# A change to a kernel

A Trainium2 kernel in raw Bass. Each change is traced through the code before it is run; then its result is given, and at the end why.

## The inputs

From the reference program:

~~~python
D_MODEL = 1024
BATCH = 1
SEQ = 512
DEPTH = 1
PLE_DIM = 256
HEAD_DIM = 64
A_Q_HEADS = 8
A_KV_HEADS = 2
A_GROUP = A_Q_HEADS // A_KV_HEADS
A_WINDOW = 128
B_HEADS = 8
B_PATTERNS = ((128, 1), (512, 4), (2048, 16))
N_HEADS_TOTAL = A_Q_HEADS + B_HEADS
A_Q = A_Q_HEADS * HEAD_DIM
A_KV = A_KV_HEADS * HEAD_DIM
B_W = B_HEADS * HEAD_DIM
D_IN = A_Q + 2 * A_KV + 3 * B_W
D_MIX = A_Q + B_W
D_FF = 2816
NUM_BUCKETS = 32
MAX_DISTANCE = 2048
BLOCK = 128
EPS = 1e-6
NEG_INF = -1e30
DEPTH_2 = 2
CTX_LEN = 256
GRID_W = 64
FOURIER_WIDTH = D_MODEL // 4
N_FOURIER_HEADS = 4
FOURIER_HEAD_DIM = FOURIER_WIDTH // N_FOURIER_HEADS
V_HEAD_DIM = 64
QK_NOPE_DIM = 64
QK_ROPE_DIM = 32
QK_HEAD_DIM = QK_NOPE_DIM + QK_ROPE_DIM
N_MLA_HEADS = (D_MODEL - FOURIER_WIDTH) // V_HEAD_DIM
MLA_WIDTH = N_MLA_HEADS * V_HEAD_DIM
Q_LORA_RANK = 384
KV_LORA_RANK = 128
MIX_WIDTH = FOURIER_WIDTH + MLA_WIDTH
IN_PROJ_WIDTH = FOURIER_WIDTH + Q_LORA_RANK + KV_LORA_RANK + QK_ROPE_DIM
def setup_inputs(seed=0):
    out = dict(first_inputs(seed))
    for name, value in second_inputs(seed + 1).items():
        if name != "x":
            out[name + "_2"] = value
    return out
def setup_inputs(seed=0):
    import zlib
    import numpy as np
    out = dict(_drawn_inputs(seed))
    spreads = {}
    factors = {'sinks': 8.0,
     'ffn2_pre_g': 2.878,
     'ffn2_post_g': 4.119,
     'ple_pre_g': 5.462,
     'ctx_2': 7.904,
     'c_ctx_2': 2.847,
     'b_ada_2': 3.662,
     'g_mix_2': 8.0,
     'b_fourier_2': 8.0,
     'g_q_a_2': 8.0,
     'w_q_b_2': 3.04,
     'g_kv_a_2': 8.0,
     'g_ffn_2': 8.0,
     'b_dw_2': 8.0,
     'g_final_2': 2.829}
    for name, (base, spread) in spreads.items():
        noise = np.random.default_rng([zlib.crc32(name.encode()), seed]).standard_normal(out[name].shape)
        drawn = base * np.exp(spread * noise) if base else spread * noise
        out[name] = __import__('jax').numpy.asarray(drawn.astype(out[name].dtype))
    for name, factor in factors.items():
        out[name] = (out[name] * factor).astype(out[name].dtype)
    return out
~~~

## The kernel

This version passes the check below. Parts that the changes do not touch are left out, as marked.

~~~python
from contextlib import ExitStack
import math
import numpy as np
import concourse.bass as bass
from concourse import mybir
F32 = mybir.dt.float32
F32R = mybir.dt.float32r
ALU = mybir.AluOpType
ACT = mybir.ActivationFunctionType
AX_X = mybir.AxisListType.X
P = 128
D = 1024
KD = D // P
TL, TC = 512, 256
# ... lines 15 to 18 left out
HL = 4
BODY = 4
HD = 64
# ... lines 22 to 25 left out
MLA_H, NOPE, ROPE = 12, 64, 32
# ... lines 27 to 82 left out
    def __init__(self, sem, primed=0):
        self.sem, self.n, self.primed = sem, primed, primed
    def span(self, units):
        s = Span(self.sem, self.n)
        self.n += units
        return s
class Span:
    def __init__(self, sem, base):
        self.sem, self.base = sem, base
    def on(self, k):
        v = self.base + k + 1
        return self.sem, max(v, 0) if isinstance(v, int) else v
# ... lines 95 to 104 left out
def build(nc, d):
    ctx = ExitStack()
    with ctx:
# ... lines 108 to 117 left out
        KB = 1024
# ... lines 119 to 137 left out
        XN = place["next"]
        xnh = sb("xnh", [P, KD, TL], F32R)
        xnl = sb("xnl", [P, KD, TL], F32R)
        HM = place["next"]
# ... lines 142 to 185 left out
        k2 = sb("k2", [96, MLA_H, TL + TC], at=HM + 24 * KB)
        v2 = sb("v2", [P, 6, MLA_H * HD], at=HM + 60 * KB)
# ... lines 188 to 201 left out
        cnh = sb("cnh", [P, 4, TL], F32R, at=XN + 4 * KB)
        cnl = sb("cnl", [P, 4, TL], F32R, at=XN + 20 * KB)
        yout = sb("yout", [P, KD, TL], at=XN)
        ps = ctx.enter_context(nc.psum_tensor("ps", [P, 8, TL], F32))
# ... lines 206 to 240 left out
        hi_done, lo_done, used = r["slab_hi"].span(0), r["slab_lo"].span(0), r["slab_used"].span(0)
# ... lines 242 to 244 left out
        def load(e, s0, i):
            e.wait_ge(*lo_done.on(s0 + BODY * i - RAW))
# ... lines 247 to 249 left out
        def split_hi(e, s0, i=0):
            if isinstance(i, int) and s0 + BODY * i >= count["slabs"]:
                return
            e.wait_ge(raw_full[s0 % RAW], 16 * (s0 // RAW + 1) + 16 * (BODY // RAW) * i)
            e.wait_ge(*used.on(s0 + BODY * i - HL))
            n = width(s0, i)
            e.activation(whi[:, s0 % HL, 0:n], raw[:, s0 % RAW, 0:n], ACT.Copy).then_inc(hi_done.sem, 1)
        def split_lo(e, s0, i=0):
            if isinstance(i, int) and s0 + BODY * i >= count["slabs"]:
                return
            e.wait_ge(*hi_done.on(s0 + BODY * i))
            n = width(s0, i)
            e.tensor_tensor(wlo[:, s0 % HL, 0:n], raw[:, s0 % RAW, 0:n], whi[:, s0 % HL, 0:n].bitcast(F32),
                            ALU.subtract).then_inc(lo_done.sem, 1)
        def slab(s0):
            return whi[:, s0 % HL, :], wlo[:, s0 % HL, :]
        def ring_act(e, base, n, evac=lambda j, i: None):
            def step(j, i):
                e.wait_ge(*used.on(base + BODY * i + j))
# ... lines 269 to 271 left out
        def ring_dve(e, base, n, evac=lambda j, i: None):
            def step(j, i):
                e.wait_ge(*used.on(base + BODY * i + j))
# ... lines 275 to 277 left out
        def ring_pe(e, base, n, mms):
            def step(j, i):
                e.wait_ge(*lo_done.on(base + BODY * i + j))
                mms(j, i, *slab(base + j)).then_inc(used.sem, 1)
            units(e, n, BODY, step)
        def mm3(e, out, a, b, start, stop):
            e.matmul(out, a[0], b[0], start=start, stop=False, skip_group_check=True)
            e.matmul(out, a[0], b[1], start=False, stop=False, skip_group_check=True)
            return e.matmul(out, a[1], b[0], start=False, stop=stop, skip_group_check=True)
        def blk(pair, b, n=P):
            return tuple(w[:, b * n:(b + 1) * n] for w in pair)
        def dense(e, out, w, acts, T, kb=KD, wait_k=None):
# ... lines 290 to 309 left out
        class Setup:
# ... lines 311 to 351 left out
            def act_tables(self, e):
                e.wait_ge(*self.mm.on(0))
                e.activation(tab[:], ps[:, 4:8, 0:NTAB // 2], ACT.Copy, scale=8.0).then_inc(self.tsb.sem, 1)
# ... lines 355 to 362 left out
            def pe(self, e):
                e.wait_ge(*self.const.on(3))
# ... lines 365 to 387 left out
        class Norm:
# ... lines 389 to 407 left out
            def pe_stats(self, e, first=0, last=None):
                for n in range(first, self.n if last is None else last):
                    e.wait_ge(*self.sq.on(n))
                    e.matmul(ps[:, self.bank, 0:self.T], ones[:], self.t["sq"][:, n % 4, 0:self.T], start=n == 0,
                             stop=n == self.n - 1, skip_group_check=True).then_inc(self.ss.sem, 1)
# ... lines 413 to 420 left out
            def act_scaled(self, e, first=0, last=None):
                for at in range(first, self.n if last is None else last):
                    n = self.order[at]
                    self.ready(e, n)
                    e.activation(self.outs[0][:, n, :], self.srcs[n], ACT.Copy, scale=self.gain(n)).then_inc(self.hi.sem, 1)
# ... lines 426 to 439 left out
            def dve_tiles(self, e, first=0, last=None):
                last = self.n if last is None else last
# ... lines 442 to 462 left out
        class Modulation:
# ... lines 464 to 479 left out
            def act(self, e, a, slot):
                for v, (done, p_) in enumerate(((self.prod, prod[:]), (self.prod_d, ada[:, slot, :]))):
                    e.wait_ge(*done.on(a))
                    e.activation(p_, p_, ACT.Copy, accum_out=mod[:, self.l, bass.ds(a, 1), v]).then_inc(self.acc.sem, 1)
# ... lines 484 to 498 left out
            def on(self, n):
                sp, k = self.units[n]
                return sp.on(k)
        class PreNorm:
            def __init__(self, stream, ready, gain, shift, post=None, host=None, whole=False, late=False,
# ... lines 504 to 506 left out
                self.norm = Norm([xs[:, n, 0:T] for n in range(KD)], ready, T, D,
                                 t or (nt_r2 if late else pn_ffn if whole else nt), gain, shift, (xnh, xnl),
                                 bank=bank, order=post.order if late and post else None)
# ... lines 510 to 528 left out
            def pe(self, e):
                if self.late:
                    return
                if self.stats:
                    self.norm.pe_stats(e)
                    keep_busy(e, 5, 6)
                if not self.tiles:
                    e.wait_ge(*self.host.out.on(KD - 1))
# ... lines 537 to 560 left out
            def pe(self, e):
                self.norm.pe_stats(e, self.sums)
                keep_busy(e, 6, 6)
# ... lines 564 to 582 left out
        class GateUp:
# ... lines 584 to 593 left out
            def pe(self, e):
                T, acts = self.T, (xnh, xnl)
                def mms(j, i, hi, lo):
                    if j % 2 == 0:
                        e.wait_ge(*self.h.on(2 * i + j // 2 - 2))
                    if self.pre.late:
                        if j == 0 and isinstance(i, int):
                            return dense_and_sums(e, ps[:, j, :], (hi, lo), self.pre)
                        mm = dense(e, ps[:, j, :], (hi, lo), acts, T)
                        return mm
                    mm = dense(e, ps[:, j, 0:T], (hi, lo), acts, T,
                               wait_k=(lambda k: e.wait_ge(*self.xn.on(k))) if j == 0 else None)
                    return mm
                if self.pre.late:
                    def first(j, i):
                        e.wait_ge(*lo_done.on(self.base + BODY * i + j))
                        mms(j, i, *slab(self.base + j)).then_inc(used.sem, 1)
                        if j == 0 and isinstance(i, int):
                            self.pre.norm.pe_stats(e, KD - 1)
                        if self is ffn1.gu and j == BODY - 1 and isinstance(i, int):
                            setup.pe_tables(e)
                    return units(e, 2 * KF, BODY, first, 1)
                ring_pe(e, self.base, 2 * KF, mms)
            def act(self, e):
                T = self.T
                def hid(m, q):
                    e.wait_ge(*self.h.on(m))
                    e.activation(hmh[:, bass.ds(m, 1), 0:T].rearrange("p a t -> p (a t)"), hbuf[:, q, 0:T],
                                 ACT.Copy).then_inc(self.h_hi.sem, 1)
# ... lines 623 to 645 left out
                def step(j, i):
                    e.wait_ge(*used.on(self.base + BODY * i + j))
# ... lines 648 to 658 left out
            def dve(self, e):
# ... lines 660 to 684 left out
                def step(j, i):
                    q, m = j // 2, 2 * i + j // 2
                    e.wait_ge(*used.on(self.base + BODY * i + j))
# ... lines 688 to 712 left out
        class Down:
# ... lines 714 to 731 left out
            def bank(self, n):
# ... lines 733 to 737 left out
            def pe(self, e):
                T = self.T
                def step(hf, b, j, i, k):
                    e.wait_ge(*lo_done.on(b + BODY * i + j))
                    if hf == 0:
                        e.wait_ge(*self.gu.h_lo.on(2 * k + 1))
                    if self is ffn1.down and hf == 0 and isinstance(k, int) and k == 0:
                        e.wait_ge(*setup.tsb.on(0))
                    w = slab(b + j)
                    for kk in range(2):
                        act = tuple(h[:, bass.ds(2 * k + kk, 1), 0:T].rearrange("p a t -> p (a t)") for h in (hmh, hml))
                        for n in range(4):
                            mm = mm3(e, ps[:, self.bank(4 * hf + n), 0:T], blk(w, kk * 4 + n), act,
                                     isinstance(k, int) and k == 0 and kk == 0, True)
                    mm.then_inc(used.sem, 1)
                    if self.guest is not None and hf == 1 and isinstance(k, int):
                        if k == 1:
                            e.wait_ge(*self.out.on(0))
                            self.guest.pe_stats(e, 0, 4)
                        elif k == 2:
                            self.guest.pe_stats(e, 4)
                self.halves(e, step)
            def act(self, e):
                def step(hf, b, j, i, k):
                    e.wait_ge(*used.on(b + BODY * i + j))
                    split_hi(e, b + j + HL, i)
                    if self.gate is None and hf == 1 and isinstance(k, int) and k == 0:
                        for n in range(4):
                            e.activation(fsb[:, n, :], ps[:, self.bank(n), :], ACT.Copy).then_inc(self.fsb.sem, 1)
# ... lines 767 to 779 left out
            def update(self, e, hf):
                xs, T = self.stream
                for n in range(4 * hf, 4 * hf + 4):
                    e.scalar_tensor_tensor(out=xs[:, n, 0:T], in0=ps[:, self.bank(n), 0:T], scalar=self.gate(n),
                                           in1=xs[:, n, 0:T], op0=ALU.mult, op1=ALU.add).then_inc(self.out.sem, 1)
            def dve(self, e):
                def step(hf, b, j, i, k):
                    e.wait_ge(*used.on(b + BODY * i + j))
# ... lines 788 to 790 left out
                    split_lo(e, b + j + HL, i)
# ... lines 792 to 801 left out
        class Ffn:
            def __init__(self, l, pre_gain, post_gain, ready, post, order=tuple(range(KD))):
# ... lines 804 to 806 left out
                def f_ready(e, n):
                    if n < 4:
                        e.wait_ge(*down.fsb.on(n))
                    else:
                        e.wait_ge(*used.on(down.base + 2 * Down.SH - 1))
                srcs = [fsb[:, n, :] if n < 4 else ps[:, n - 4, :] for n in range(KD)]
                self.post = down.post = PostNorm(srcs, f_ready, pn_ffn, lambda n: col(post_gain, n), True, 4, order)
            def pe(self, e):
                self.pre.pe(e)
                self.gu.pe(e)
                self.down.pe(e)
                self.post.pe(e)
# ... lines 819 to 821 left out
                self.down.act(e)
                self.post.act(e)
            def dve(self, e):
                self.pre.dve(e)
                self.gu.dve(e)
                self.down.dve(e)
                self.post.dve(e)
            def pool(self, e):
                self.gu.pool(e)
        class Attention:
            def __init__(self, heads, tt, tiles, q, k, v, qst, p, pt, mix, dk, scale, ready, q0=0, kslot=None,
                         key0=0, vt0=0, mix0=0, dsplit=0, q_ready=None):
                self.heads, self.tt, self.tiles, self.q, self.k, self.v, self.qst_buf, self.p, self.pt, self.mix = heads, tt, tiles, q, k, v, qst, p, pt, mix
                self.dk, self.scale, self.ready, self.q0, self.kslot, self.key0, self.vt0, self.mix0, self.dsplit = dk, scale, ready, q0, kslot, key0, vt0, mix0, dsplit
                self.U, self.q_ready = 2 * tt, q_ready
                n = heads * tt
                self.S, self.mx, self.negm, self.exp, self.rinv, self.PT, self.pv = (
                    r[name].span(n) for name in ("S", "mx", "negm", "exp", "rinv", "PT", "pv"))
                self.cp_a, self.cp_d = r["cp_a"].span(n), r["cp_d"].span(n if dsplit else 0)
                self.qst, self.o = r["qst"].span(heads), r["o"].span(heads)
            def unit(self, u):
                h, qt = divmod(u, self.tt)
                return h, h % 2, qt, u % self.U
            def cols_of(self, qt):
                t = self.tiles(qt)
                return t[0] * P, len(t) * P
            def s_ap(self, j, lo, n):
                return ps[:, 2 * (j % 2):2 * (j % 2) + 2, :].rearrange("p a t -> p (a t)")[:, lo:lo + n]
            def pool(self, e):
                self.q_ready(e)
# ... lines 852 to 857 left out
            def scores(self, e, u):
# ... lines 859 to 863 left out
                for lo in range(0, n, 512):
                    m = min(512, n - lo)
                    at = self.key0 + c0 + lo
# ... lines 867 to 870 left out
            def turn(self, e, u):
# ... lines 872 to 874 left out
                if self.dsplit:
# ... lines 876 to 881 left out
            def values(self, e, u):
                h, par, qt, j = self.unit(u)
                e.wait_ge(*self.cp_a.on(u))
                if self.dsplit:
                    e.wait_ge(*self.cp_d.on(u))
                if qt == 0:
                    e.wait_ge(*self.o.on(h - 2))
                ts = self.tiles(qt)
                at = self.kslot(h) * HD
                for i_, t in enumerate(ts):
                    mm = e.matmul(ps[:, 6 + par, qt * HD:(qt + 1) * HD], self.pt[:, j % 2, i_ * P:(i_ + 1) * P],
                                  self.v[:, self.vt0 + t, at:at + HD], start=(i_ == 0), stop=(i_ == len(ts) - 1),
                                  skip_group_check=True)
                mm.then_inc(self.pv.sem, 1)
            def pe(self, e):
                if self.tt < 4:
                    keep_busy(e, 5, 7)
                self.ready(e)
                n = self.heads * self.tt
                for u in range(n + 3):
                    if u < n:
                        self.scores(e, u)
                    if 2 <= u < n + 2:
                        self.turn(e, u - 2)
                    if u >= 3:
                        self.values(e, u - 3)
# ... lines 908 to 916 left out
            def copy_first(self, e, u):
                h, par, qt, j = self.unit(u)
                e.wait_ge(*self.PT.on(u))
                e.tensor_copy(self.pt[:, j % 2, 0:self.dsplit], ps[:, 4, 0:self.dsplit]).then_inc(self.cp_d.sem, 1)
# ... lines 921 to 926 left out
            def finish(self, e, u):
# ... lines 928 to 933 left out
                at = h * HD + self.mix0
                e.tensor_tensor(self.mix[:, 0:self.tt, at:at + HD],
                                ps[:, 6 + par, 0:self.tt * HD].rearrange("p (t c) -> p t c", c=HD),
                                rinv[:, j0:j0 + self.tt].unsqueeze(2).broadcast_to([P, self.tt, HD]),
                                ALU.mult).then_inc(self.o.sem, 1)
            def dve(self, e):
                n = self.heads * self.tt
                for u in range(n + 4):
                    if u < n:
                        self.row_max(e, u)
                    if 2 <= u < n + 2:
                        if self.dsplit:
# ... lines 946 to 949 left out
            def copy_rest(self, e, u):
# ... lines 951 to 953 left out
                n -= self.dsplit
                e.activation(self.pt[:, j % 2, self.dsplit:self.dsplit + n], ps[:, 5 if self.dsplit else 4, 0:n],
                             ACT.Copy).then_inc(self.cp_a.sem, 1)
# ... lines 957 to 970 left out
        class MixTurn:
# ... lines 972 to 975 left out
            def pe(self, e):
                self.ready(e)
                for c in range(self.n):
                    if c >= 4:
                        e.wait_ge(*self.out.on(c - 4))
                    for t in range(self.tt):
                        mm = e.transpose(ps[:, c % 4, t * P:(t + 1) * P], self.mix[:, t, c * P:(c + 1) * P], ident[:])
                    mm.then_inc(self.mm.sem, 1)
            def act(self, e):
                T = self.tt * P
                for c in range(self.n):
                    e.wait_ge(*self.mm.on(c))
                    e.activation(self.outs[0][:, c, 0:T], ps[:, c % 4, 0:T], ACT.Copy).then_inc(self.hi.sem, 1)
# ... lines 989 to 994 left out
        class Mixer1:
            EARLY, N, H, STEPS = 5, len(IN1), 16, 18
            BANKS = ((7,), (5,), (2,), (7,), (5,), (2,), (5,), (7,), (2, 5), (2, 5), (7, 5), (7, 5), (7,), (5,), (7,), (7,),
# ... lines 998 to 1037 left out
            def s_ap(self, h, qt):
                _, n = self.keys(h, qt)
                bank, at = (qt // 2, 256 * (qt % 2)) if h < 8 else ((1, 384), (2, 0), (1, 0), (0, 0))[qt]
# ... lines 1041 to 1044 left out
            def st(self, what, h, qt):
# ... lines 1046 to 1051 left out
            def project(self, e, s):
                kind, j = IN1[s]
                banks = self.BANKS[s]
                e.wait_ge(*lo_done.on(self.base + s))
# ... lines 1056 to 1070 left out
                mm.then_inc(used.sem, 1)
            def turn_va(self, e):
# ... lines 1073 to 1076 left out
                mm.then_inc(self.vt.sem, 1)
# ... lines 1078 to 1116 left out
            def values(self, e, h):
# ... lines 1118 to 1128 left out
                for kt in (range(4) if b_head else (0, 2, 1, 3)):
# ... lines 1130 to 1136 left out
                    p_ = tuple(self.pt(h, lo, at[kt], n) for lo in range(2))
# ... lines 1138 to 1140 left out
            def pe(self, e):
                for s in range(self.EARLY):
                    self.project(e, s)
                self.turn_va(e)
                self.scores(e, 0)
                for k in range(self.STEPS):
                    if k >= 2:
                        self.values(e, k - 2)
                    if 0 <= k - 1 < self.H:
                        self.turn(e, k - 1)
                    if k + 1 < self.H:
                        self.scores(e, k + 1)
                    if self.EARLY + k < self.N:
                        self.project(e, self.EARLY + k)
            def v_pair(self, t, hf):
                return t[:, 384 + 384 * hf:768 + 384 * hf].rearrange("p (g s c) -> p g s c", s=3, c=HD)[:, :, 0:3:2, :]
            def act_in(self, e, s):
                kind, j = IN1[s]
                e.wait_ge(*used.on(self.base + s))
                bank = self.BANKS[s][0]
# ... lines 1161 to 1171 left out
                elif kind == "va":
                    e.activation(vt1[:], ps[:, bank, :], ACT.Identity, bias=col("b_in", 13)).then_inc(self.in_hi.sem, 1)
                elif j % 2 == 1:
                    for t in range(4):
                        src = ps[:, self.BANKS[s][t // 2], 256 * (t % 2):256 * (t % 2) + 256]
                        e.activation(self.v_pair(vh[:, t, :], j // 2), src.rearrange("p (g s c) -> p g s c", s=2, c=HD),
                                     ACT.Copy).then_inc(self.in_hi.sem, 1)
# ... lines 1179 to 1183 left out
            def act(self, e):
# ... lines 1185 to 1189 left out
                e.wait_ge(*self.vt.on(0))
                for dup in range(2):
                    e.activation(self.va_at(vh, dup), self.va_src(), ACT.Copy).then_inc(self.va_hi.sem, 1)
# ... lines 1193 to 1203 left out
            def exponents(self, e, h):
                if h < 8:
                    e.wait_ge(*self.snk.on(h))
                for u, qt, _ in self.order(h):
                    _, n = self.keys(h, qt)
                    at = self.p_at(h, qt)
                    p_ = sp[h % 2][:, at:at + n + int(h < 8)]
                    e.wait_ge(*self.cmb.on(u))
                    e.activation(p_, p_, ACT.Exp, bias=self.st(0, h, qt), scale=-1.0,
                                 accum_out=self.st(1, h, qt)).then_inc(self.exp.sem, 1)
# ... lines 1214 to 1227 left out
            def dve_in(self, e, s):
                kind, j = IN1[s]
                e.wait_ge(*used.on(self.base + s))
                bank, hi0 = self.BANKS[s][0], self.hi0[s]
# ... lines 1232 to 1254 left out
            def combine(self, e, h):
# ... lines 1256 to 1258 left out
                for u, qt, bank_done in self.order(h):
# ... lines 1260 to 1262 left out
                    e.tensor_tensor_reduce(out=sp[h % 2][:, at:at + n], in0=self.s_ap(h, qt), in1=strip[h % 2][:, g0:g0 + n],
                                           scale=-0.125, scalar=negs[:, h:h + 1], op0=ALU.add, op1=ALU.min,
                                           accum_out=self.st(0, h, qt)).then_inc(self.cmb.sem, 1)
# ... lines 1266 to 1301 left out
            def pool(self, e):
# ... lines 1303 to 1307 left out
                e.wait_ge(*self.vt.on(0))
# ... lines 1309 to 1311 left out
                for h in range(self.H):
                    e.wait_ge(*self.rinv.on(h))
                    for qt in range(4):
                        _, n = self.keys(h, qt)
                        p_ = sp[h % 2][:, self.p_at(h, qt):self.p_at(h, qt) + n]
                        e.tensor_scalar(p_, p_, stat[:, 2, h % 2, qt:qt + 1], None, ALU.mult).then_inc(self.scl.sem, 1)
                    if h + 2 < 8:
                        self.sink_columns(e, h + 2)
        class OutProj:
# ... lines 1321 to 1325 left out
            def pe(self, e):
                self.ready(e)
                def mms(j, i, hi, lo):
                    k = BODY * i + j
                    e.wait_ge(*self.out.on(k - 4))
                    return dense(e, ps[:, j, 0:self.T], (hi, lo), self.acts, self.T)
                if self.post is not None:
                    for n in range(KD):
                        e.wait_ge(*lo_done.on(self.base + n))
                        mms(n % 4, n // 4, *slab(self.base + n)).then_inc(used.sem, 1)
                        if n >= 1:
                            self.post.norm.pe_stats(e, n - 1, n)
                    return
                if self.guest is None:
                    return ring_pe(e, self.base, KD, mms)
                for h in range(2):
                    ring_pe(e, self.base + 4 * h, 4, lambda j, i, hi, lo: mms(j, h, hi, lo))
                    self.guest.pe_stats(e, 4 * h, 4 * h + 4)
                keep_busy(e, 6, 6)
            def act(self, e):
# ... lines 1346 to 1352 left out
                for n in range(KD):
                    e.wait_ge(*used.on(self.base + n))
# ... lines 1355 to 1370 left out
        class Embed:
# ... lines 1372 to 1378 left out
            def pe(self, e):
                for n in range(KD):
                    e.wait_ge(*lo_done.on(self.base + n))
                    if n >= 4:
                        e.wait_ge(*self.gs.on(n - 4))
                    if n == 0:
                        dense_and_sums(e, ps[:, 0, :], slab(self.base), self.pre).then_inc(used.sem, 1)
                        self.pre.norm.pe_stats(e, KD - 1)
                    else:
                        dense(e, ps[:, n % 4, :], slab(self.base + n), (xnh, xnl), TL).then_inc(used.sem, 1)
                    if n == 3:
                        self.guest.pe_stats(e, 0, 4)
                    if n == 5:
                        self.guest.pe_stats(e, 4)
                e.wait_ge(*self.p_lo.on(0))
                for s in range(2):
                    e.wait_ge(*lo_done.on(self.base + KD + s))
                    for n in range(4):
                        e.wait_ge(*self.gs.on(4 + n))
                        if s:
                            e.wait_ge(*self.y.on(n))
                        for k in range(2):
                            mm = mm3(e, ps[:, n, :], blk(slab(self.base + KD + s), 2 * n + k), (ph[:, k, :], pl[:, k, :]),
                                     k == 0, k == 1)
                        mm.then_inc(self.e.sem if n < 3 else used.sem, 1)
            def act(self, e):
# ... lines 1405 to 1408 left out
                for n in range(KD):
# ... lines 1410 to 1412 left out
                    if n == 3:
                        e.wait_ge(s_pload, 16)
                        e.activation(ph[:], p_raw[:], ACT.Copy).then_inc(self.p_hi.sem, 1)
# ... lines 1416 to 1424 left out
            def dve(self, e):
                e.wait_ge(*self.pre.norm.rs.on(0))
                for n in range(KD):
                    e.wait_ge(*used.on(self.base + n))
# ... lines 1429 to 1435 left out
                for s in range(2):
                    self.guest.dve_tiles(e, 4 * s, 4 * s + 4)
                    for n in range(4):
                        if n < 3:
                            e.wait_ge(*self.e.on(3 * s + n))
                        else:
                            e.wait_ge(*used.on(self.base + KD + s))
# ... lines 1443 to 1447 left out
        class LatentIn:
# ... lines 1449 to 1459 left out
            def pe(self, e):
                T, acts = self.T, (xnh, xnl)
                by_k = lambda kb: e.wait_ge(*self.xn.on(kb))
                if self.side is not None:
                    e.wait_ge(*emb.y.on(5))
                for k in range(self.first, 7):
                    s = self.base + k - self.first
                    e.wait_ge(*lo_done.on(s))
# ... lines 1468 to 1480 left out
                    mm.then_inc(used.sem, 1)
# ... lines 1482 to 1484 left out
            def act(self, e):
# ... lines 1486 to 1488 left out
                for k in range(self.first, 7):
                    s = self.base + k - self.first
                    e.wait_ge(*used.on(s))
                    if k == 1:
                        for t in range(self.tt):
                            e.activation(finh[:, t, :], ps[:, t, 0:256], ACT.Copy).then_inc(self.fin_hi.sem, 1)
                    if 2 <= k < 6:
                        e.activation(cq[:, k - 2, 0:T], ps[:, (5, 6, 7, 4)[k - 2], 0:T], ACT.Copy).then_inc(self.cq.sem, 1)
# ... lines 1497 to 1501 left out
            def dve(self, e):
                T = self.T
                for k in range(self.first, 7):
                    s = self.base + k - self.first
                    e.wait_ge(*used.on(s))
# ... lines 1507 to 1522 left out
            def act_spread(self, e):
                e.wait_ge(*self.kr.on(0))
                src = k2[64:96, 0:1, self.key0:self.key0 + self.T].broadcast_to([32, MLA_H - 1, self.T])
                e.dma_start(k2[64:96, 1:MLA_H, self.key0:self.key0 + self.T], src).then_inc(s_krope, 16)
        def rotary(e, out, bank, slot, T, rot):
            e.tensor_tensor(rt2[64:96, slot, 0:T], ps[96:128, bank, 0:T], rope[96:128, 0:T], ALU.mult).then_inc(rot.sem, 1)
            e.tensor_tensor(out, ps[64:96, bank, 0:T], rope[64:96, 0:T], ALU.mult).then_inc(rot.sem, 1)
# ... lines 1530 to 1532 left out
        class Fourier:
# ... lines 1534 to 1541 left out
            def pe(self, e):
# ... lines 1543 to 1545 left out
                for s in range(self.nd):
                    e.wait_ge(*lo_done.on(self.base + s))
# ... lines 1548 to 1553 left out
                    mm.then_inc(used.sem, 1)
# ... lines 1555 to 1558 left out
                e.wait_ge(*lo_done.on(s))
# ... lines 1560 to 1573 left out
                mm.then_inc(used.sem, 1)
            def act(self, e):
# ... lines 1576 to 1578 left out
                for s in range(self.nd):
                    e.wait_ge(*used.on(self.base + s))
                    split_hi(e, self.base + s + HL)
                self.inp.act_spread(e)
                for c in range(4):
                    e.activation(pqh[:, c, 0:T], ps[:, c, 0:T], ACT.Copy).then_inc(self.pq_hi.sem, 1)
# ... lines 1585 to 1587 left out
                for c in range(2):
                    e.activation(fh[:, c, 0:T], ps[:, 5 + c, 0:T], ACT.Copy).then_inc(self.f_hi.sem, 1)
                self.nq.act_hi(e)
                self.nkv.act_hi(e)
                e.wait_ge(*used.on(self.base + self.nd))
# ... lines 1593 to 1596 left out
            def dve(self, e):
                T = self.T
                for s in range(self.nd):
                    e.wait_ge(*used.on(self.base + s))
                    split_lo(e, self.base + s + HL)
# ... lines 1602 to 1618 left out
                split_lo(e, self.base + self.nd + HL)
        class NormOnly:
# ... lines 1621 to 1626 left out
            def pe(self, e):
                self.norm.pe_stats(e)
# ... lines 1629 to 1631 left out
        class QProj:
            def __init__(self, T, norm, rotate, four):
                self.T, self.norm, self.rotate, self.four = T, norm, rotate, four
                self.base = take("slabs", MLA_H // 2)
                narrow.update(range(self.base, self.base + MLA_H // 2))
                self.a = r["ev_a"].span(MLA_H)
                self.v = r["q_add"].span(MLA_H if rotate else 0)
                self.rot = r["rot"].span(2 * MLA_H if rotate else 0)
            def pe(self, e):
                T = self.T
                keep_busy(e, 3, 2)
                e.wait_ge(*self.norm.out.on(2))
                e.wait_ge(*self.four.four.on(1))
                for s in range(MLA_H // 2):
                    e.wait_ge(*lo_done.on(self.base + s))
                    for hh in range(2):
                        h = 2 * s + hh
                        if h >= 4:
                            e.wait_ge(*self.a.on(h - 4))
                            if self.rotate:
                                e.wait_ge(*self.rot.on(2 * (h - 4) + 1))
                        for k in range(3):
                            mm = mm3(e, ps[:, h % 4, 0:T], blk(slab(self.base + s), 3 * hh + k),
                                     (cnh[:, k, 0:T], cnl[:, k, 0:T]), k == 0, k == 2)
                    mm.then_inc(used.sem, 1)
            def act(self, e):
                T = self.T
                n = NOPE if self.rotate else NOPE + ROPE
                for s in range(MLA_H // 2):
# ... lines 1661 to 1667 stand in the diff
                    e.wait_ge(*used.on(self.base + s))
                    if self.rotate:
                        for h in (2 * s, 2 * s + 1):
# ... lines 1671 to 1677 stand in the diff
        class KVProj:
# ... lines 1679 to 1755 stand in the diff
        class Final:
            def __init__(self, ready):
                self.norm = Norm([x[:, n, :] for n in range(KD)], ready, TL, D, nt, lambda n: col("g_final", n),
                                 plain=yout)
            def act(self, e):
                self.norm.act_squares(e)
                self.norm.act_std(e)
                for n in range(KD):
# ... lines 1764 to 1766 left out
            def pe(self, e):
                self.norm.pe_stats(e)
# ... lines 1769 to 1771 left out
        class Keys:
            def __init__(self, l, x_ready, host):
                self.pre = PreNorm((cx, TC), x_ready, lambda n: gains[:, l, 1, 0, n:n + 1], lambda n: mod[:, l, n, 1:2],
                                   None, host, True)
                inp = self.inp = LatentIn(TC, self.pre.out, TL, False, False)
                nk = Norm([cq[:, 3, 0:TC]], lambda e, n: inp.cq_ready(e, 3), TC, P, nt2, lambda n: col(f"g_kv{l}", n),
                          lambda n: col("zero", n), (cnh[:, 3:4, :], cnl[:, 3:4, :]), bank=7)
                self.norm = NormOnly(nk)
                self.kv = KVProj(TC, nk, TL)
            def pe(self, e):
# ... lines 1782 to 1788 stand in the diff
                self.norm.act(e)
                self.inp.act_spread(e)
                self.kv.act(e)
            def dve(self, e):
                self.pre.dve(e)
                self.inp.dve(e)
                self.norm.dve(e)
                self.kv.dve(e)
        class Mixer:
            def __init__(self, l, st, x_ready, host=None, pre=None):
                T, xs, key0 = ((TL, x, 0), (TC, cx, TL))[st]
                self.own_pre = pre is None
                self.pre = pre or PreNorm((xs, T), x_ready, lambda n: gains[:, l, st, 0, n:n + 1],
                                          lambda n: mod[:, l, n, st:st + 1], None, host)
                inp = self.inp = LatentIn(T, self.pre.out, key0, st == 0, True)
                zero = lambda n: col("zero", n)
                nq = Norm([cq[:, c, 0:T] for c in range(3)], lambda e, n: inp.cq_ready(e, n), T, 3 * P, nt,
                          lambda n: col(f"g_q{l}", n), zero, (cnh, cnl))
                nk = Norm([cq[:, 3, 0:T]], lambda e, n: inp.cq_ready(e, 3), T, P, nt2, lambda n: col(f"g_kv{l}", n),
                          zero, (cnh[:, 3:4, :], cnl[:, 3:4, :]), bank=7)
                four = self.four = Fourier(l, T, inp, nq, nk)
                qp = self.qp = QProj(T, nq, st == 0, four)
                kv = self.kv = KVProj(T, nk, key0, qp)
                spread = inp.spread + 1
                def q_ready(e):
                    e.wait_ge(*qp.a.on(MLA_H - 1))
                    if qp.rotate:
                        e.wait_ge(*qp.v.on(MLA_H - 1))
                def ready(e):
                    q_ready(e)
                    e.wait_ge(*kv.a.on(MLA_H // 2 + kv.tt - 1))
                    e.wait_ge(*kv.v.on(MLA_H // 2 + kv.tt - 1))
                    e.wait_ge(s_krope, 16 * spread)
                keys = (lambda qt: list(range(6))) if st == 0 else (lambda qt: [0, 1])
                att = self.att = Attention(MLA_H, T // P, keys, q2, k2, v2, qst2, p2, pt2, mix2, 96, MLA_SCALE, ready,
                                           kslot=lambda h: h, key0=0 if st == 0 else TL, vt0=0 if st == 0 else 4,
                                           dsplit=512 if st == 0 else 0, q_ready=q_ready)
                turn = self.turn = MixTurn(mix2, 6, T // P, (m2h, m2l), lambda e: e.wait_ge(*att.o.on(MLA_H - 1)))
                def mixed(e):
                    e.wait_ge(*four.four.on(1))
                    e.wait_ge(*turn.out.on(5))
                acts = [(xnh[:, k, 0:T], xnl[:, k, 0:T]) for k in range(2)] + \
                    [(m2h[:, k, 0:T], m2l[:, k, 0:T]) for k in range(6)]
                self.out = OutProj(T, acts, mixed, (xs, T), lambda n: mod[:, l, bass.ds(16 + n, 1), st], ("x", "cx")[st])
            def pe(self, e):
                if self.own_pre:
                    self.pre.pe(e)
# ... lines 1836 to 1842 stand in the diff
            def act(self, e):
                if self.own_pre:
                    self.pre.act(e)
                self.inp.act(e)
                self.four.act(e)
                self.qp.act(e)
                self.kv.act(e)
                self.att.act(e)
                self.turn.act(e)
                self.out.act(e)
            def dve(self, e):
# ... lines 1854 to 1858 left out
                self.kv.dve(e)
# ... lines 1860 to 1865 left out
        class LatentFfn:
            def __init__(self, l, st, x_done, host=None, whole=False):
                T, xs = ((TL, x), (TC, cx))[st]
                self.pre = PreNorm((xs, T), lambda e, n: e.wait_ge(*x_done.on(n)), lambda n: gains[:, l, st, 1, n:n + 1],
                                   lambda n: mod[:, l, 24 + n, st:st + 1], None, host, whole)
                self.gu = GateUp(T, self.pre, conv=l)
                self.down = Down(T, self.gu, (xs, T), lambda n: mod[:, l, 40 + n, st:st + 1], ("x", "cx")[st])
            def pe(self, e):
                self.pre.pe(e)
                self.gu.pe(e)
                self.down.pe(e)
# ... lines 1877 to 1887 left out
        after = lambda sp: (lambda e, n: e.wait_ge(*sp.on(n)))
# ... lines 1889 to 1891 left out
        pre1 = PreNorm((x, TL), after(ffn1.post.out), lambda n: col("attn_pre_g", n), lambda n: col("zero", n), ffn1.post)
# ... lines 1893 to 1896 left out
        post1 = outp.post = PostNorm(f_tiles, after(outp.out), pn_hm, lambda n: col("attn_post_g", n), False, KD, sums=KD - 1)
        ffn2 = Ffn(1, "ffn2_pre_g", "ffn2_post_g", after(post1.out), post1, (4, 5, 6, 7, 0, 1, 2, 3))
        pre2 = PreNorm((x, TL), after(ffn2.post.out), lambda n: col("ple_pre_g", n), lambda n: col("zero", n), ffn2.post, late=True)
        emb = Embed(pre2, ffn2.gu.mods)
        c_pre = PreNorm((cx, TC), lambda e, n: e.wait_ge(s_block2, 32), lambda n: gains[:, 0, 1, 0, n:n + 1],
                        lambda n: mod[:, 0, n, 1:2], t=nt_c, bank=5)
        emb.guest = c_pre.norm
        post2 = PostNorm([f_e[:, n, :] for n in range(KD)], after(emb.y), pn_hm, lambda n: col("ple_post_g", n), False,
                         bank=3)
# ... lines 1906 to 1913 left out
        last = Final(after(x_ffn1.down.out))
# ... lines 1915 to 2028 left out
def latent_slabs(i, l, st, full):
    T = (TL, TC)[st]
# ... lines 2031 to 2047 left out
    kv = i["w_kv_b_2"][l].reshape(P, MLA_H, 2, HD)
# ... lines 2049 to 2118 left out
~~~

## The check

Each version is built for the chip and then run in the instruction-level simulator with its race detector on. The run must end, and the outputs must be finite and agree with the reference within bounds. A version can fail by a data race, a semaphore race, a deadlock, NaN or inf, wrong values, a read of memory that it has not written, or a refusal by the build. The simulator fills memory that was never written with NaN and refuses most reads of bytes that still belong to an earlier tile.

## Change 1, to the kernel above

~~~diff
--- before.py
+++ after.py
@@ -1661,7 +1661,8 @@
                     e.wait_ge(*used.on(self.base + s))
                     for h in (2 * s, 2 * s + 1):
                         e.activation(q2[0:n, h, 0:T], ps[0:n, h % 4, 0:T], ACT.Copy).then_inc(self.a.sem, 1)
-                    split_hi(e, self.base + s + HL)
+                    if s < MLA_H // 2 - 1:
+                        split_hi(e, self.base + s + HL)
             def dve(self, e):
                 T = self.T
                 for s in range(MLA_H // 2):
@@ -1671,7 +1672,8 @@
                             if h >= 2:
                                 e.wait_ge(*self.v.on(h - 2))
                             rotary(e, q2[64:96, h, 0:T], h % 4, h % 2, T, self.rot)
-                    split_lo(e, self.base + s + HL)
+                    if s < MLA_H // 2 - 1:
+                        split_lo(e, self.base + s + HL)
             def pool(self, e):
                 for h in range(MLA_H if self.rotate else 0):
                     rotary_add(e, q2[64:96, h, 0:self.T], h % 2, self.T, self.rot, 2 * h, self.v)
@@ -1679,77 +1681,85 @@
             guest = None
             def __init__(self, T, norm, key0, after=None):
                 self.T, self.tt, self.norm, self.key0, self.after = T, T // P, norm, key0, after
+                self.kb, self.vb = ((0, 1, 2, 3, 5, 6), (2, 0)) if after is None else ((4, 5, 6, 7, 4, 5), (0, 2, 6, 0))
                 self.base = take("slabs", 2)
                 if after is not None:
                     narrow.update((self.base, self.base + 1))
-                n = MLA_H // 2 + self.tt
-                self.vt = r["vt"].span(self.tt)
+                self.PAIRS = MLA_H // 2
+                n = self.PAIRS + self.tt
+                self.vt = r["vt"].span(n - 2)
                 self.a, self.v = r["ev_a"].span(n), r["ev_d"].span(n)
-            def pe(self, e):
+            def pe_keys(self, e):
                 T = self.T
                 e.wait_ge(*self.norm.out.on(0))
+                e.wait_ge(*lo_done.on(self.base))
+                for p_ in range(self.PAIRS):
+                    if p_ >= 4 and self.after is not None:
+                        e.wait_ge(*self.a.on(p_ - 4))
+                        e.wait_ge(*self.v.on(p_ - 4))
+                    mm = mm3(e, ps[:, self.kb[p_], 0:T], blk(slab(self.base), p_), (cnh[:, 3, 0:T], cnl[:, 3, 0:T]), True, True)
+                    mm.then_inc(self.vt.sem if p_ < self.PAIRS - 1 else used.sem, 1)
+            def pe_values(self, e):
+                if self.guest is not None:
+                    self.guest.pe_stats(e, 0, 4)
+                e.wait_ge(*lo_done.on(self.base + 1))
+                w = slab(self.base + 1)
                 if self.after is not None:
                     e.wait_ge(*self.after.a.on(MLA_H - 1))
                     if self.after.rotate:
                         e.wait_ge(*self.after.rot.on(2 * MLA_H - 1))
-                e.wait_ge(*lo_done.on(self.base))
-                for p_ in range(MLA_H // 2):
-                    if p_ >= 4:
-                        e.wait_ge(*self.a.on(p_ - 4))
-                        e.wait_ge(*self.v.on(p_ - 4))
-                    mm = mm3(e, ps[:, p_ % 4, 0:T], blk(slab(self.base), p_), (cnh[:, 3, 0:T], cnl[:, 3, 0:T]), True, True)
-                    if p_ == 3:
-                        mm.then_inc(self.vt.sem, 1)
-                mm.then_inc(used.sem, 1)
-                if self.guest is not None:
-                    self.guest.pe_stats(e, 0, 4)
-                e.wait_ge(*lo_done.on(self.base + 1))
-                w = slab(self.base + 1)
                 for t in range(self.tt):
-                    last = MLA_H // 2 + t - 2 if t >= 2 else (5 if t == 0 else 3)
-                    e.wait_ge(*self.a.on(last))
-                    e.wait_ge(*self.v.on(last))
+                    if t == 2 or self.after is None:
+                        e.wait_ge(*self.a.on(3))
+                        e.wait_ge(*self.v.on(3))
+                    elif t == 3:
+                        e.wait_ge(*self.a.on(self.PAIRS))
+                        e.wait_ge(*self.v.on(self.PAIRS))
                     act = tuple(c[:, 3, t * P:(t + 1) * P] for c in (cnh, cnl))
-                    mm3(e, ps[:, 2 * (t % 2), :], act, tuple(a[:, 0:512] for a in w), True, True)
-                    mm = mm3(e, ps[:, 2 * (t % 2) + 1, 0:256], act, tuple(a[:, 512:768] for a in w), True, True)
+                    bank = self.vb[t]
+                    mm3(e, ps[:, bank, :], act, tuple(a[:, 0:512] for a in w), True, True)
+                    mm = mm3(e, ps[:, bank + 1, 0:256], act, tuple(a[:, 512:768] for a in w), True, True)
                     mm.then_inc(self.vt.sem if t < self.tt - 1 else used.sem, 1)
                 if self.guest is not None:
                     self.guest.pe_stats(e, 4)
+            def pair_ready(self, e, p_):
+                if p_ < self.PAIRS - 1:
+                    e.wait_ge(*self.vt.on(p_))
+                else:
+                    e.wait_ge(*used.on(self.base))
+            def tile_ready(self, e, t):
+                if t < self.tt - 1:
+                    e.wait_ge(*self.vt.on(self.PAIRS - 1 + t))
+                else:
+                    e.wait_ge(*used.on(self.base + 1))
             def act(self, e):
                 T, k0 = self.T, self.key0
                 if self.guest is not None:
                     self.guest.act_squares(e, 0, 4)
-                for p_ in range(MLA_H // 2):
-                    if p_ == 0:
-                        e.wait_ge(*self.vt.on(0))
-                    if p_ == 4:
-                        e.wait_ge(*used.on(self.base))
-                    e.activation(k2[0:HD, 2 * p_, k0:k0 + T], ps[0:HD, p_ % 4, 0:T], ACT.Copy).then_inc(self.a.sem, 1)
+                for p_ in range(self.PAIRS):
+                    self.pair_ready(e, p_)
+                    e.activation(k2[0:HD, 2 * p_, k0:k0 + T], ps[0:HD, self.kb[p_], 0:T], ACT.Copy).then_inc(self.a.sem, 1)
+                if self.after is not None:
+                    split_hi(e, self.base - 1 + HL)
                 split_hi(e, self.base + HL)
                 for t in range(self.tt):
                     self.tile_ready(e, t)
-                    e.activation(v2[:, k0 // P + t, 0:512], ps[:, 2 * (t % 2), :], ACT.Copy).then_inc(self.a.sem, 1)
+                    e.activation(v2[:, k0 // P + t, 0:512], ps[:, self.vb[t], :], ACT.Copy).then_inc(self.a.sem, 1)
                 split_hi(e, self.base + 1 + HL)
                 if self.guest is not None:
                     self.guest.act_squares(e, 4)
                     self.guest.act_std(e)
-            def tile_ready(self, e, t):
-                if t < self.tt - 1:
-                    e.wait_ge(*self.vt.on(t + 1))
-                else:
-                    e.wait_ge(*used.on(self.base + 1))
             def dve(self, e):
                 T, k0 = self.T, self.key0
-                for p_ in range(MLA_H // 2):
-                    if p_ == 0:
-                        e.wait_ge(*self.vt.on(0))
-                    if p_ == 4:
-                        e.wait_ge(*used.on(self.base))
-                    e.tensor_copy(k2[0:HD, 2 * p_ + 1, k0:k0 + T], ps[HD:P, p_ % 4, 0:T]).then_inc(self.v.sem, 1)
+                for p_ in range(self.PAIRS):
+                    self.pair_ready(e, p_)
+                    e.tensor_copy(k2[0:HD, 2 * p_ + 1, k0:k0 + T], ps[HD:P, self.kb[p_], 0:T]).then_inc(self.v.sem, 1)
+                if self.after is not None:
+                    split_lo(e, self.base - 1 + HL)
                 split_lo(e, self.base + HL)
                 for t in range(self.tt):
                     self.tile_ready(e, t)
-                    e.tensor_copy(v2[:, k0 // P + t, 512:768], ps[:, 2 * (t % 2) + 1, 0:256]).then_inc(self.v.sem, 1)
+                    e.tensor_copy(v2[:, k0 // P + t, 512:768], ps[:, self.vb[t] + 1, 0:256]).then_inc(self.v.sem, 1)
                 split_lo(e, self.base + 1 + HL)
                 if self.guest is not None:
                     self.guest.dve_rstd(e)
@@ -1782,7 +1792,8 @@
                 self.pre.pe(e)
                 self.inp.pe(e)
                 self.norm.pe(e)
-                self.kv.pe(e)
+                self.kv.pe_keys(e)
+                self.kv.pe_values(e)
             def act(self, e):
                 self.pre.act(e)
                 self.inp.act(e)
@@ -1836,7 +1847,8 @@
                 self.inp.pe(e)
                 self.four.pe(e)
                 self.qp.pe(e)
-                self.kv.pe(e)
+                self.kv.pe_keys(e)
+                self.kv.pe_values(e)
                 self.att.pe(e)
                 self.turn.pe(e)
                 self.out.pe(e)
~~~

### Trace

1. Hunks in order.
   - QProj.act and QProj.dve: the last trip (s=5) no longer calls `split_hi`/`split_lo` for slab base+5+HL.
   - KVProj.__init__: new bank tables `kb` and `vb`; the `vt` span grows from tt to n-2.
   - KVProj.pe becomes `pe_keys` and `pe_values`. Key pairs go to banks 4,5,6,7,4,5 (after a QProj) or 0,1,2,3,5,6 (Keys). Value tiles start at bank 0,2,6,0 or 2,0. The a/v waits are rearranged.
   - `pair_ready`/`tile_ready`, act and dve: one semaphore step per pair, plus the displaced split.
   - Keys.pe and Mixer.pe call both halves in succession.

2. Do the `vt` counts fit? Pairs 0 to 4 increment `vt` (5), and tiles 0 to tt-2 add tt-1. The total is tt+4, and n-2 = 6+tt-2 = tt+4. `pair_ready(4)` waits `vt.on(4)`, which is the fifth increment. `tile_ready(0)` waits `vt.on(5)`, the first tile. Pair 5 is counted by `used.on(self.base)` and the last tile by `used.on(self.base + 1)`. Both spans are filled exactly, so closed.

3. Could the moved split starve PE? With QProj's base called b, KVProj's base is b+6. Slab b+6 is split at QProj s=2, slab b+7 at s=3, slab b+8 at s=4. The displaced slab is b+9, now split after the six key copies by `split_hi(e, self.base - 1 + HL)`. The next split is b+10, so the slab order on `hi_done` and `lo_done` is unchanged. Keys need `lo_done.on(self.base)` = b+6 and values need b+7, both supplied inside QProj. PE's wait for pairs 4 and 5 is on a/v of pairs 0 and 1, which need only `vt`. No cycle. In Keys, `after` is None and no QProj precedes it, so nothing was displaced there.

4. Do the keys overwrite anything live in banks 4 to 7? `pe_keys` follows QProj on PE, which waited `self.four.four.on(1)` and `self.norm.out.on(2)`; `pe_keys` itself waits `self.norm.out.on(0)` for the bank 7 norm. Fourier's `fh` reads come from banks 5 and 6, and cq's from 5,6,7,4, ahead of those norms. The full Fourier DVE lines are left out, but the printed waits cover the earlier readers of these banks as far as they are shown.

5. Mixer with T=512 (st=0, tt=4), by hand.
   - Pairs 0..3 go to banks 4..7. Pair 4 goes to bank 4 after a.on(0), v.on(0); pair 5 to bank 5 after a.on(1), v.on(1).
   - Tile 0 uses banks 0,1 and tile 1 banks 2,3. QProj heads 8..11 sat there, released by `self.after.a.on(MLA_H - 1)` and `rot.on(2 * MLA_H - 1)`.
   - Tile 2 uses banks 6,7, holding pairs 2 and 3, released by a.on(3), v.on(3).
   - Tile 3 uses banks 0,1 after a.on(6), v.on(6), the tile 0 copies.
   - Attention with tt=4 skips `keep_busy` and goes to `self.ready(e)`, which waits a and v at 6+4-1 = 9, the last copies. This case closes.

6. Mixer with T=256 (st=1, tt=2), by hand. `kb` is again (4,5,6,7,4,5), since `after` is the QProj. Tile 0 uses banks 0,1 and tile 1 banks 2,3. In `pe_values` the a/v waits of KVProj stand under `if t == 2 or self.after is None` and `elif t == 3`. With t in {0,1} and `after` set, neither runs. The last KVProj evacuations PE has waited on are therefore a.on(1), v.on(1), from pair 5's turn. Copies of pairs 2,3,4,5 (banks 6,7,4,5) are unacknowledged when PE leaves `pe_values`.

7. What does PE do next? Mixer.pe calls `self.att.pe(e)`, whose first lines are `if self.tt < 4: keep_busy(e, 5, 7)` and only then `self.ready(e)`. With tt=2 the branch is taken before any wait on kv.a or kv.v. Question: does it touch a bank that holds key pairs? The body of `keep_busy` is left out. Its printed calls are (5,6), (6,6), (5,7), (3,2), which read as a count and a bank, with filler matmuls as the purpose. TensorE has PSUM as its only output, so the filler must write some bank. If the last number is the bank, it is 7, holding pair 3. If the middle number is the bank, it is 5, holding pair 5. Both are read by `e.activation(k2[0:HD, 2 * p_, ...], ps[0:HD, self.kb[p_], 0:T]` and `e.tensor_copy(k2[0:HD, 2 * p_ + 1, ...], ps[HD:P, self.kb[p_], 0:T])`.

8. Does another wait order those reads before the filler? `lo_done.on(self.base + 1)` was satisfied by QProj's s=3 split, earlier on DVE than the pair copies. `after.a.on(11)` is the last q copy, also earlier on ACT. `after.rot` is absent without rotation. The six matmuls of each value tile are merely time, not order. Nothing printed orders copy 3 or copy 5 before the filler write.

9. Was the old code clear of this? Its keys lived in banks 0..3, and tile 0 waited a.on(5), v.on(5), covering all pairs. Its values also lived in banks 0..3. Banks 4..7 held no KVProj data, so filler in bank 5 or 7 before `ready` was harmless. The change both moved keys into that bank and removed the waits on the last pairs for tt=2. The Trainium skill's PSUM page says a TensorE write against a ScalarE or VectorE read on one bank and quadrant is a collision whatever the address, and asks for a guard per bank.

10. Keys (after None, tt=2): tile 0 into banks 2,3 and tile 1 into banks 0,1 each wait a.on(3), v.on(3), which covers pairs 0..3. Pairs 4 and 5 in banks 5 and 6 get no PE wait here. The guest's stats bank and the PE work following Keys are in left-out lines, so no finding is drawn there.

11. Operand legality: all new PSUM slices are one bank wide (512 or 256 fp32). ScalarE and VectorE read fp32 from PSUM, and partition starts are 0 and HD=64, as before. No buffer grows.

12. Weighing. Counts, slab order and the 512-column mixer hold. The context mixer (tt=2) lets the filler matmuls write a bank from which ACT and DVE may still be copying key pairs, with no wait between. A race detector reports the missing order even if timing happens to be kind. The remaining doubt is the unseen body of `keep_busy`, which could conceivably target another place or wait. The forecast is a data race in PSUM.

Verdict before the run: it fails with a data race (chance of passing: 17 in 100).

### Result

The version failed with a data race.

~~~text
PsumBankConflict: PSUM bank conflict (core 0): PE WRITE(ps) and the earlier Activation READ(ps) both use PSUM bank 7, partitions 0-31, and nothing orders them: the earlier instruction is Activation instruction #848 and engine PE is only synchronized with Activation instructions through #846.
Prior Instruction I-12331 : ACT Activation wait:S[vt]>=5 out=[dt.float32@k2_111_set+5120:[[9216, 64], [1, 256]]] in=[dt.float32@ps_set+3584:[[4096, 64], [1, 256]], 0, 1, 0] func=ActivationFunctionType.Copy  update:S[ev_a]++1
Current Instruction I-4606 :  PE Matmult out=[dt.float32@ps_set+3584:[[4096, 128], [1, 512]]] in=[dt.float32@ident_50_set:[[128, 128], [0, 4], [1, 128]], dt.float32@ones_51_set:[[128, 128], [1, 128]]] start_tensor_calc=True stop_tensor_calc=True tile_size=(128, 128) tile_position=(0, 0) 
~~~

## Trying a fix

Steps 6 to 8 found it. The PE write is `keep_busy(e, 5, 7)`; Activation #848 copies pair 3 from bank 7, while PE's wait on pair 1 reaches only #846. PE must await all pair copies before leaving `pe_values`; Keys' pairs 4 and 5 share the omission.

~~~diff
--- before.py
+++ after.py
@@ -1721,4 +1721,7 @@
                     mm = mm3(e, ps[:, bank + 1, 0:256], act, tuple(a[:, 512:768] for a in w), True, True)
                     mm.then_inc(self.vt.sem if t < self.tt - 1 else used.sem, 1)
+                if self.tt < 4:
+                    e.wait_ge(*self.a.on(self.PAIRS - 1))
+                    e.wait_ge(*self.v.on(self.PAIRS - 1))
                 if self.guest is not None:
                     self.guest.pe_stats(e, 4)
~~~

Both copy streams are in order, so waiting for a and v at pair 5 covers banks 4 to 7 before the filler and banks 5 and 6 in Keys. All six pairs are already signalled by `pe_keys`, so the waits form no cycle and alter no count. The remaining risk is a hidden conflict in left-out lines, chiefly Keys' guest statistics, which run before these waits in a bank not shown; likely it is neither 5 nor 6. Chance of passing: 80 in 100.

The patched version passed the check.

The pass shows the filler is now ordered after the pair copies in the simulator; it was not run on a chip. The patch cures the fault, but waits for pairs 4 and 5 too, although bank 7 holds only pair 3, so it orders more than the reported fault needs. The body of `keep_busy` is left out; that the PE write is `keep_busy(e, 5, 7)` is read from its bank 7 and from that call's place before `self.ready(e)`. In `Keys` nothing shows that the waits were needed. That the guest's bank is neither 5 nor 6 was a guess at left-out lines. If a guest is set, only its first four statistics matmuls, `pe_stats(e, 0, 4)`, run before the new waits; those of `pe_stats(e, 4)` run after them.

## Why change 1 failed

The deciding rule is in the message and in the Trainium skill's PSUM page: a TensorE write and a ScalarE read of one bank and quadrant must be ordered. Before the change, value tile 0 waited for `self.a.on(5)` and `self.v.on(5)`, and the keys lay outside the filler's bank.

On a chip, if the two overlap, the page gives an error and wrong read data, and a late copy would read filler. Whether they overlap depends on timing (not run).

The trace in hindsight. The forecast was right, by the reported cause. Steps 6 and 7 decided it: with two value tiles after a QProj, `pe_values` makes no wait on KVProj's own a or v, so PE has waited only as far as pair 1, and the filler comes before `self.ready(e)`.

Step 7 read the unseen `keep_busy` arguments and left banks 7 and 5 both open; the result settles bank 7. Step 4 leaned on Fourier lines left out, and step 10 left banks 5 and 6 of `Keys` open. The patched version adds waits on all pairs there as well, so its pass does not tell whether `Keys` had a fault of its own. Step 11 calls slices of 256 fp32 one bank wide; they are half a bank wide, and each lies within one bank.

To carry over. When a change moves tiles to other PSUM banks, or removes waits or makes them conditional, trace every case of the condition and check what orders the other engines' accesses to each bank before PE's next write to the same bank and quadrant, filler included.
